# Per-pair score products split into late and early query halves, with score banks, masks and buffers re-laid, and one low-part weight split per pair moved to GpSimd

A Trainium2 kernel in raw Bass, reviewed for correctness before it was run.

## The reference

~~~python
import jax, jax.numpy as jnp
from jax import lax
import numpy as np
D_MODEL = 1024
BATCH = 1
SEQ = 512
DEPTH = 1
CHUNK = 64
RWKV_HEADS = 16
RWKV_HEAD_DIM = 64
RWKV_DIM = RWKV_HEADS * RWKV_HEAD_DIM
DECAY_LORA = 64
ICL_LORA = 64
GATE_LORA = 128
RWKV_COLS = 3 * RWKV_DIM + DECAY_LORA + ICL_LORA + GATE_LORA
RWKV_SPLITS = (RWKV_DIM, 2 * RWKV_DIM, 3 * RWKV_DIM, 3 * RWKV_DIM + DECAY_LORA, 3 * RWKV_DIM + DECAY_LORA + ICL_LORA)
GN_EPS = 64e-5
ATT_HQ = 16
ATT_HKV = 4
ATT_GROUP = ATT_HQ // ATT_HKV
ATT_DH = 64
WINDOW = 128
WINDOW_CHUNKS = WINDOW // CHUNK
Q_COLS = ATT_HQ * ATT_DH
KV_COLS = ATT_HKV * ATT_DH
QKV_COLS = Q_COLS + 2 * KV_COLS
N_BRANCH = 2
GATE_COLS = N_BRANCH * D_MODEL
IN_COLS = RWKV_COLS + QKV_COLS + GATE_COLS
D_FF = 2816
CONV_WIDTH = 3
RMS_EPS = 1e-6
NEG_INF = -1e30
kernel_name = 'hybrid_rwkv7_swa_sink_convffn'
def rmsnorm(x, g):
    xf = x.astype(jnp.float32)
    y = xf * lax.rsqrt(jnp.mean(xf * xf, axis=-1, keepdims=True) + RMS_EPS)
    return (y * g.astype(jnp.float32)).astype(x.dtype)
def token_shift(z):
    return jnp.pad(z[:, :-1], ((0, 0), (1, 0), (0, 0)))
def rwkv7_time_mix(z, mu, w0, w2, a0, a2, g2, k_k, k_a, r_k, lnx_w, lnx_b):
    B, T, _ = z.shape
    f32 = jnp.float32
    z = z + (token_shift(z) - z) * mu
    r, k, v, zw, za, zg = jnp.split(z, RWKV_SPLITS, axis=-1)
    w_log = -jax.nn.softplus(-(w0 + jnp.tanh(zw) @ w2).astype(f32)) - 0.5
    decay = jnp.exp(-jnp.exp(w_log))
    a = jax.nn.sigmoid((a0 + za @ a2).astype(f32))
    g = jax.nn.sigmoid(zg) @ g2
    def heads(t):
        return t.reshape(B, T, RWKV_HEADS, RWKV_HEAD_DIM)
    kf = k.astype(f32)
    kk = heads(kf * k_k.astype(f32))
    kk = kk / jnp.maximum(jnp.sqrt(jnp.sum(kk * kk, axis=-1, keepdims=True)), 1e-12)
    k_mod = kf * (1.0 + (a - 1.0) * k_a.astype(f32))
    rh, wh, kh, vh, ah = heads(r.astype(f32)), heads(decay), heads(k_mod), heads(v.astype(f32)), heads(a)
    def tm(t):
        return jnp.swapaxes(t, 0, 1)
    def step(S, inp):
        r_t, w_t, k_t, v_t, aa_t, bb_t = inp
        sa = jnp.einsum('bhvk,bhk->bhv', S, aa_t)
        S = S * w_t[:, :, None, :] + sa[..., None] * bb_t[:, :, None, :] + v_t[..., None] * k_t[:, :, None, :]
        y_t = jnp.einsum('bhvk,bhk->bhv', S, r_t)
        return S, y_t
    S0 = jnp.zeros((B, RWKV_HEADS, RWKV_HEAD_DIM, RWKV_HEAD_DIM), f32)
    _, y = lax.scan(step, S0, (tm(rh), tm(wh), tm(kh), tm(vh), tm(-kk), tm(kk * ah)))
    y = tm(y)
    mean = jnp.mean(y, axis=-1, keepdims=True)
    var = jnp.mean(jnp.square(y - mean), axis=-1, keepdims=True)
    y = (y - mean) * lax.rsqrt(var + GN_EPS)
    y = y.reshape(B, T, RWKV_DIM) * lnx_w.astype(f32) + lnx_b.astype(f32)
    bonus = jnp.sum(rh * kh * r_k.astype(f32), axis=-1, keepdims=True) * vh
    y = (y + bonus.reshape(B, T, RWKV_DIM)) * g.astype(f32)
    return y.astype(z.dtype)
def window_sink_attention(q, k, v, sink):
    B, T, _ = q.shape
    f32 = jnp.float32
    n_chunks = T // CHUNK
    qb = q.reshape(B, n_chunks, CHUNK, ATT_HKV, ATT_GROUP, ATT_DH).astype(f32)
    kb = k.reshape(B, n_chunks, CHUNK, ATT_HKV, ATT_DH).astype(f32)
    vb = v.reshape(B, n_chunks, CHUNK, ATT_HKV, ATT_DH).astype(f32)
    pad = ((0, 0), (WINDOW_CHUNKS - 1, 0), (0, 0), (0, 0), (0, 0))
    kp = jnp.pad(kb, pad)
    vp = jnp.pad(vb, pad)
    keys = jnp.concatenate([kp[:, i:i + n_chunks] for i in range(WINDOW_CHUNKS)], axis=2)
    vals = jnp.concatenate([vp[:, i:i + n_chunks] for i in range(WINDOW_CHUNKS)], axis=2)
    key_chunk = (jnp.arange(n_chunks)[:, None] - (WINDOW_CHUNKS - 1)
                 + jnp.repeat(jnp.arange(WINDOW_CHUNKS), CHUNK)[None, :])
    valid = key_chunk >= 0
    s = jnp.einsum('bcqhgd,bckhd->bchgqk', qb, keys) * (ATT_DH ** -0.5)
    s = jnp.where(valid[None, :, None, None, None, :], s, NEG_INF)
    sink_logit = jnp.broadcast_to(sink.astype(f32).reshape(ATT_HKV, ATT_GROUP)[None, None, :, :, None, None],
                                  s.shape[:-1] + (1,))
    p = jax.nn.softmax(jnp.concatenate([s, sink_logit], axis=-1), axis=-1)[..., :-1]
    o = jnp.einsum('bchgqk,bckhd->bcqhgd', p, vals)
    return o.reshape(B, T, Q_COLS).astype(q.dtype)
def conv_ffn(h, w_up, conv_w, conv_b, w_down):
    T = h.shape[1]
    u = h @ w_up
    up = jnp.pad(u, ((0, 0), (CONV_WIDTH - 1, 0), (0, 0)))
    c = conv_b + sum(conv_w[i] * up[:, i:i + T] for i in range(CONV_WIDTH))
    gate, val = jnp.split(c, 2, axis=-1)
    return (jax.nn.silu(gate) * val) @ w_down
def setup_inputs(seed: int = 0) -> dict:
    key = jax.random.key(seed)
    ks = jax.random.split(key, 32)
    f32 = jnp.float32
    L = DEPTH
    def nrm(k, shape, scale):
        return jax.random.normal(k, shape, f32) * scale
    return {
        'x': nrm(ks[0], (BATCH, SEQ, D_MODEL), 1.0),
        'norm1_g': 1.0 + nrm(ks[1], (L, D_MODEL), 0.05),
        'w_in': nrm(ks[2], (L, D_MODEL, IN_COLS), D_MODEL ** -0.5),
        'rwkv_mu': jax.random.uniform(ks[3], (L, RWKV_COLS), f32),
        'w0': jax.random.uniform(ks[4], (L, RWKV_DIM), f32, -6.0, 0.0),
        'w2': nrm(ks[5], (L, DECAY_LORA, RWKV_DIM), 0.1),
        'a0': nrm(ks[6], (L, RWKV_DIM), 0.5),
        'a2': nrm(ks[7], (L, ICL_LORA, RWKV_DIM), ICL_LORA ** -0.5),
        'g2': nrm(ks[8], (L, GATE_LORA, RWKV_DIM), GATE_LORA ** -0.5),
        'k_k': 0.85 + nrm(ks[9], (L, RWKV_DIM), 0.05),
        'k_a': 1.0 + nrm(ks[10], (L, RWKV_DIM), 0.05),
        'r_k': nrm(ks[11], (L, RWKV_HEADS, RWKV_HEAD_DIM), 0.1),
        'lnx_w': 1.0 + nrm(ks[12], (L, RWKV_DIM), 0.05),
        'lnx_b': nrm(ks[13], (L, RWKV_DIM), 0.02),
        'b_qkv': nrm(ks[14], (L, QKV_COLS), 0.02),
        'attn_sink': nrm(ks[15], (L, ATT_HQ), 1.0),
        'gate_b': nrm(ks[16], (L, GATE_COLS), 0.1),
        'w_proj_a': nrm(ks[17], (L, RWKV_DIM, D_MODEL), RWKV_DIM ** -0.5),
        'w_proj_b': nrm(ks[18], (L, Q_COLS, D_MODEL), Q_COLS ** -0.5),
        'w_out': nrm(ks[19], (L, D_MODEL, D_MODEL), D_MODEL ** -0.5),
        'norm2_g': 1.0 + nrm(ks[20], (L, D_MODEL), 0.05),
        'w_up': nrm(ks[21], (L, D_MODEL, 2 * D_FF), D_MODEL ** -0.5),
        'conv_w': nrm(ks[22], (L, CONV_WIDTH, 2 * D_FF), CONV_WIDTH ** -0.5),
        'conv_b': nrm(ks[23], (L, 2 * D_FF), 0.02),
        'w_down': nrm(ks[24], (L, D_FF, D_MODEL), D_FF ** -0.5),
        'normf_g': 1.0 + nrm(ks[25], (D_MODEL,), 0.05),
    }
def reference(x, norm1_g, w_in, rwkv_mu, w0, w2, a0, a2, g2, k_k, k_a, r_k, lnx_w, lnx_b,
              b_qkv, attn_sink, gate_b, w_proj_a, w_proj_b, w_out, norm2_g, w_up, conv_w,
              conv_b, w_down, normf_g):
    for l in range(DEPTH):
        h = rmsnorm(x, norm1_g[l])
        z = h @ w_in[l]
        z_rwkv, z_qkv, z_gate = jnp.split(z, (RWKV_COLS, RWKV_COLS + QKV_COLS), axis=-1)
        z_qkv = z_qkv + b_qkv[l]
        q, k, v = jnp.split(z_qkv, (Q_COLS, Q_COLS + KV_COLS), axis=-1)
        gates = jax.nn.sigmoid(z_gate + gate_b[l])
        g_a, g_b = jnp.split(gates, N_BRANCH, axis=-1)
        y_a = rwkv7_time_mix(z_rwkv, rwkv_mu[l], w0[l], w2[l], a0[l], a2[l], g2[l],
                             k_k[l], k_a[l], r_k[l], lnx_w[l], lnx_b[l]) @ w_proj_a[l]
        y_b = window_sink_attention(q, k, v, attn_sink[l]) @ w_proj_b[l]
        x = x + (g_a * y_a + g_b * y_b) @ w_out[l]
        x = x + conv_ffn(rmsnorm(x, norm2_g[l]), w_up[l], conv_w[l], conv_b[l], w_down[l])
    return rmsnorm(x, normf_g)
_drawn_inputs = setup_inputs
def setup_inputs(seed=0):
    import zlib
    import numpy as np
    out = dict(_drawn_inputs(seed))
    spreads = {}
    factors = {'w2': 4.484,
     'k_k': 4.216,
     'k_a': 3.26,
     'lnx_w': 3.757,
     'lnx_b': 8.0,
     'b_qkv': 4.393,
     'attn_sink': 8.0,
     'gate_b': 4.425,
     'conv_b': 4.033}
    for name, (base, spread) in spreads.items():
        noise = np.random.default_rng([zlib.crc32(name.encode()), seed]).standard_normal(out[name].shape)
        drawn = base * np.exp(spread * noise) if base else spread * noise
        out[name] = __import__('jax').numpy.asarray(drawn.astype(out[name].dtype))
    for name, factor in factors.items():
        out[name] = (out[name] * factor).astype(out[name].dtype)
    return out
~~~

## The kernel before

This version passed the check below.

Parts that the change does not touch are left out, as marked.

~~~python
from contextlib import ExitStack, contextmanager
import numpy as np
import concourse.bass as bass
from concourse import mybir
F32 = mybir.dt.float32
F32R = mybir.dt.float32r
F16 = mybir.dt.float16
U32 = mybir.dt.uint32
ALU = mybir.AluOpType
ACT = mybir.ActivationFunctionType
AX = mybir.AxisListType.X
P = 128
T = 512
D = 1024
KT = D // P
NT = T // P
C = 128
HD = 64
PAIRS = 8
DFF = 2816
FT = DFF // P
RW = 3328
QKV = 1536
AC = 64
LEVELS = 7
CHUNK_TILE = (1, 3, 5, 7, 9, 11, 13, 15)
RKV_TILES = 17
RKV_LOOP = RKV_TILES - 1
FILL_BANK = (7, 4, 7)
SCORE_BANK = (0, 1, 2, 3, 4, 5, 0, 1)
WARM = 24
HALF_EXP = float(-0.5 * np.exp(-0.5))
NEG = -1e30
KEY0 = 2 * PAIRS * 2 - 2
RAW, HL = 4, 2
N_AUX, N_QKV, N_RKV, N_GATE, N_PROJ, N_OUT, N_UP = 0, 2, 14, 38, 54, 70, 78
N_FILL = N_RKV + RKV_TILES
FILL_V = N_GATE - N_FILL
N_DOWN = N_UP + 2 * FT
FH = FT // 2
NARROW, WIDE = N_FILL - 3, N_PROJ + 2
EARLY_SUMS = 7
TURN_BANK = (0, 2, 4, 6, 3, 5, 7, 2)
LAST_COLS = (slice(512, 768), slice(768, 1024))
FIRST, SECOND, THIRD, PAIRED = 2, 4, 6, 0
SEAM = 640
PARAMS, N_PAR = {}, 0
# ... lines 48 to 52 left out
PAR_ROWS = (126, 88, 88)
def slot(n):
    return n % 2 if NARROW <= n < WIDE else n % RAW
def rkv_tile(t):
# ... lines 57 to 72 left out
def build(nc, x, norm1_g, w_in, rwkv_mu, w0, w2, a0, a2, g2, k_k, k_a, r_k, lnx_w, lnx_b,
          b_qkv, attn_sink, gate_b, w_proj_a, w_proj_b, w_out, norm2_g, w_up, conv_w,
          conv_b, w_down, normf_g, out):
    with ExitStack() as ctx:
        def sb(name, shape, dt=F32):
            return ctx.enter_context(nc.sbuf_tensor(name, shape, dt))
        def sem(name):
            return ctx.enter_context(nc.semaphore(name))
# ... lines 81 to 108 left out
        K = 1024
# ... lines 110 to 122 left out
        wlo = sb("wlo", [P, HL, KT, P], F32R)
        def over(t, name, shape, past=0):
            return nc.alloc_sbuf_tensor_at(name, shape, F32R, offset=nc.lookup_mloc(t).addr + past)
        lwh = over(raw, "lwh", [P, D], 2 * KT * P * 4)
# ... lines 127 to 131 left out
        gih = over(notfirst, "gih", [P, T])
        def size(shape, dt):
            return (int(np.prod(shape[1:])) * (2 if dt == F16 else 4) + 31) // 32 * 32
        def at(off, name, shape, dt=F32):
            assert off + size(shape, dt) <= arena_bytes, name
            return nc.alloc_sbuf_tensor_at(name, shape, dt, offset=base + off)
        def taker(off, end):
            place = [off]
            def take(name, shape, dt=F32):
                t = at(place[0], name, shape, dt)
                place[0] += size(shape, dt)
# ... lines 143 to 145 left out
        XHL, ZR, QR, KVR = 0, 32 * K, 80 * K, 96 * K
        WR = KVR + 2 * 2 * (T + AC) * 4
# ... lines 148 to 167 left out
        PREP = WR + 15 * K + 128
# ... lines 169 to 188 left out
        n1, v1, n2, yy = (take(name, [P, NT, 2, C], F16) for name in ("n1", "v1", "n2", "yy"))
        take = taker(QR, KVR)
        vp = take("vp", [P, NT, P])
        btok = take("btok", [P, NT, P])
        ktok = take("ktok", [P, NT, P])
        xf = take("xf", [P, NT, 2, C])
        up = take("up", [P, 2, P])
        zp = take("zp", [P, P])
        yrow = take("yrow", [P, P])
        stm = take("stm", [P, 2, P])
        rkones = take("rkones", [P, P])
        brow = take("brow", [P, P])
        lih = take("lih", [P, T], F32R)
        take = taker(KVR, PREP)
        gb = take("gb", [P, NT, 2, 2 * C])
        gst = take("gst", [P, 2, T])
        xx = take("xx", [P, NT, 2, C], F16)
        ysb = take("ysb", [P, T])
        gk = take("gk", [P, NT, 2, 2 * C])
        rkcols = take("rkcols", [P, P // NT])
        yah = at(XHL, "yah", [P, KT, T], F32R)
        yal = at(XHL + 16 * K, "yal", [P, KT, T], F32R)
        ybh = at(ZR + 16 * K, "ybh", [P, KT, T], F32R)
        ybl = at(ZR + 32 * K, "ybl", [P, KT, T], F32R)
        mh = at(ZR, "mh", [P, KT, T], F32R)
        ml = at(QR, "ml", [P, KT, T], F32R)
        gl = at(PREP, "gl", [P, 2, 2, T])
        gs = at(PREP + 12 * K + 32, "gs", [P, 2, 2, T])
        ta = at(KVR + 8 * K, "ta", [P, 2, T])
        who = at(KVR + 12 * K, "who", [P, 2, KT, P], F32R)
        wlo2 = at(KVR, "wlo2", [P, 2, KT, P], F32R)
        ha = at(ZR, "ha", [P, FH, 4, 2 * P])
        hb = at(ZR + 4 * K * FH, "hb", [P, FH, 3, 2 * P])
        HS = ZR + 7 * K * FH
        EARLY = 140 * K + 256
# ... lines 224 to 246 left out
        gates = nc.dram_tensor("gates_scratch", (16, P, T), F32, kind="Internal").ap()
        attn = nc.dram_tensor("attn_scratch", (P, KT, T), F32, kind="Internal").ap()
        key_rows = nc.dram_tensor("key_scratch", (P, P), F32, kind="Internal").ap()
        bonus_rows = nc.dram_tensor("bonus_scratch", (P, P), F32, kind="Internal").ap()
        wsum = nc.dram_tensor("weight_scratch", (FH, P, 4, T), F32, kind="Internal").ap()
        ps = [ctx.enter_context(nc.psum_tensor(f"ps{b}", [P, T], F32)) for b in range(8)]
# ... lines 253 to 397 left out
        out_v = out[0].rearrange("(j p) c -> p j c", p=P)
        def flat(ap):
            return ap.rearrange("p a b -> p (a b)")
        def low_half(t, lv):
            return t.rearrange("p (x b c) -> p x b c", b=2, c=1 << lv)[:, :, 0, :]
        def high_half(t, lv):
            return t.rearrange("p (x b c) -> p x b c", b=2, c=1 << lv)[:, :, 1, :]
        def load_values(n, b, late=False):
            early = NARROW // RAW * 32
            if late or (isinstance(n, int) and n >= WIDE):
# ... lines 408 to 414 left out
        def _(sp):
            def load(n, b, pieces, reuse=3):
                if reuse:
                    sp.wait_ge(w_lo, n - reuse)
                for dst, src in pieces:
                    sp.dma_start(dst, src).then_inc(loaded[b], 16)
# ... lines 421 to 514 left out
        def _(pool):
# ... lines 516 to 617 left out
            def weight_sums(k):
# ... lines 619 to 623 left out
                chain(pool.tensor_tensor(rows[:, 0, 1, :], rows[:, 1, 1, :], rows[:, 0, 1, :],
                                         ALU.subtract))
                pool.dma_start(wsum[k][:, 1], rows[:, 0, 1, :]).then_inc(wsum_stored, 16)
                chain(pool.tensor_tensor(rows[:, 1, 1, :], rows[:, 0, 1, :], rows[:, 0, 0, :],
                                         ALU.add))
                chain(pool.tensor_tensor(rows[:, 1, 0, :], rows[:, 1, 0, :], rows[:, 1, 1, :],
                                         ALU.subtract))
                pool.dma_start(wsum[k][:, 2:4], rows[:, 1]).then_inc(wsum_stored, 16)
            for k in range(3):
                weight_rows(k)
# ... lines 634 to 641 left out
            chain(pool.memset(gb[:, :, :, :], 0.0))
            own = gb[:, :, :, 0:C].rearrange("p j h t -> p (j h) t")
            pool.affine_select(out=own, in_=own, compare_op=ALU.not_equal, fill=-1.0, base=0,
                               pattern=[[0, 2 * NT], [-1, C]], channel_multiplier=1)\
                .then_inc(cleared, 1)
            def by_head(rows, c):
                return rows.rearrange("(j c) t -> c j t", j=NT)[c:c + 1].to_broadcast([HD, NT, P])
            def key_norms_in(n):
                for h in range(2):
                    pool.dma_start(kqn[h * HD:(h + 1) * HD, :].rearrange("p (j t) -> p j t", j=NT),
                                   by_head(key_rows, 2 * n + h)).then_inc(kqn_in, 16)
            def bonus_back(d):
                pool.wait_ge(std_ready, d + 1)
                pool.dma_start(bonus_rows, brow[:, :]).then_inc(brow_stored, 16)
                pool.wait_ge(brow_stored, 16 * (d + 1))
                for h in range(2):
                    pool.dma_start(z[h * HD:(h + 1) * HD, d + 8, :]
                                   .rearrange("p (j t) -> p j t", j=NT),
                                   by_head(bonus_rows, h)).then_inc(bonus_in, 16)
            pool.wait_ge(krow_ready, 1)
            pool.dma_start(key_rows, krow[:, :]).then_inc(krow_stored, 16)
            pool.wait_ge(krow_stored, 16)
            pool.wait_ge(wsum_stored, 48 * EARLY_SUMS)
            key_norms_in(0)
            attention_out(6)
            attention_out(7)
            pool.wait_ge(ops_ready, 1)
            pool.memset(gk[:, :, :, :], 0.0).then_inc(cleared, 1)
            bonus_product(0)
            pool.wait_ge(q_stored, 16 * 8)
            pool.memset(zp[:, :], 0.0).then_inc(cleared, 1)
            key_norms_in(1)
            remainder(0)
            for n in range(1, PAIRS):
                if n == PAIRS - 1:
                    for i in range(3):
                        attention_back(i)
                bonus_product(n)
                if 3 * n - 1 >= FILL_V:
                    gate_out(3 * n - 1 - FILL_V)
                remainder(n)
                bonus_back(n - 1)
                if n < PAIRS - 1:
                    pool.wait_ge(rstd_ps, n)
                    key_norms_in(n + 1)
                pool.wait_ge(bonus_in, 32 * n)
                pool.tensor_tensor(z[:, n + 7, :], z[:, n + 15, :], z[:, n + 7, :], ALU.mult)\
                    .then_inc(product_ready, 1)
                for t in (3 * n, 3 * n + 1):
                    if t >= FILL_V:
                        gate_out(t - FILL_V)
            attention_back(3)
            for u in range(2):
# ... lines 695 to 717 left out
        def _(act):
            chain = Chain(act, act_chain)
            def split(n, b, hb, first=False, late=False):
                act.wait_ge(loaded[b], load_values(n, b, late))
                if not first:
                    act.wait_ge(slot_done, n - 1)
                act.activation(flat(whi[:, hb]), flat(raw[:, b]), ACT.Copy).then_inc(w_hi, 1)
            def split_down(t):
                n, dst, kn = N_DOWN + t, (whi, whx)[t % 4 // 2], KT // 2 if t == 3 * FH else KT
                act.wait_ge(loaded[n % RAW], load_values(n, n % RAW))
                act.wait_ge(slot_done, N_DOWN if t < 4 else n - 3)
                act.activation(flat(dst[:, t % 2, 0:kn]), flat(raw[:, n % RAW, 0:kn]), ACT.Copy)\
                    .then_inc(w_hi, 1)
            def split_a(k):
                act.wait_ge(hsum_ready, k + 1)
# ... lines 733 to 848 left out
            def fill_out(t):
                n, bank = N_FILL + t, FILL_BANK[t % 3]
                if t < FILL_V:
                    keep(z[:, RKV_TILES + t, :], n, bank, RKV_TILES + t)
                    return
                g, u = t - FILL_V, (t - FILL_V) % 2
                if g >= 2:
                    act.wait_ge(gate_stored[u], 16 * (g // 2))
                biased(gst[:, u, :], n, bank, ACT.Identity, par[:, og + g:og + g + 1])
            def weights(n):
                split(n, slot(n), n % HL)
            def token_copies(n):
                if n == 0:
                    act.wait_ge(cleared, 3)
                act.wait_ge(tok_ps, n * 3 + 2)
                act.activation(flat(btok), ps[3][:, :], ACT.Copy).then_inc(tok_ready, 1)
                act.wait_ge(tok_ps, n * 3 + 3)
                act.activation(flat(ktok), ps[1][:, :], ACT.Copy).then_inc(tok_ready, 1)
            def score_copy(n):
                act.wait_ge(g_ready, n * 8 + 4)
                act.activation(n1[:, :, :, :], gb[:, :, :, 0:C], ACT.Copy).then_inc(n1_ready, 1)
            def hi_part(dst, src, i):
                act.activation(flat(dst[:, 2 * i:2 * i + 2]), flat(src[:, 2 * i:2 * i + 2]),
                               ACT.Copy).then_inc(yh_ready, 1)
            def group(t, g):
                return t[:, 2 * g:2 * g + 2].rearrange("p j h t -> p (j h t)")
            def factor_high(dst, src):
                act.activation(dst[:, :], src[:, :], ACT.Copy).then_inc(factor_hi, 1)
            def invert(n, d, following):
                def transposed(lv):
                    for g in range(2):
                        act.wait_ge(x_ps, n * (2 * LEVELS - 2) + (2 * lv + g - 1))
                        dst = high_half(group(xx, g), lv)
                        src = high_half(ps[2 * g + 1][:, :], lv)
                        act.activation(dst, src, ACT.Copy).then_inc(x_ready, 1)
# ... lines 884 to 932 left out
            for t in range(RKV_LOOP):
                if t in CHUNK_TILE:
# ... lines 935 to 940 left out
                    if c == 6:
                        act.wait_ge(w_lo, NARROW)
                        factor_high(gwh, g2s)
                        factor_high(lwh, lora)
# ... lines 945 to 985 left out
            act.wait_ge(pair_done, PAIRS - 1)
            act.activation(flat(ybh[:, 6:8]), flat(q67), ACT.Copy).then_inc(yh_ready, 1)
            act.activation(yah[:, 6, :], z[:, 6, :], ACT.Copy).then_inc(yh_ready, 1)
            norm_square(PAIRS - 1)
            deviation(PAIRS - 1, 4)
            act.wait_ge(gate_in[0], 32)
            act.activation(flat(gs[:, 0]), flat(gl[:, 0]), ACT.Sigmoid).then_inc(gate_ready, 1)
            weights(N_PROJ + 2)
            act.wait_ge(pair_done, PAIRS)
# ... lines 995 to 1011 left out
            def split_out(n, dst, done):
                b = n % RAW
                act.wait_ge(loaded[b], load_values(n, b))
                if done:
                    act.wait_ge(slot_done, done)
                act.activation(flat(dst[:, n % 2]), flat(raw[:, b]), ACT.Copy).then_inc(w_hi, 1)
            def normed(m):
                act.wait_ge(xn_ps, m + 1)
# ... lines 1020 to 1122 left out
        def _(dve):
            chain = Chain(dve, dve_chain)
            def split(n, b, hb, lo=wlo, hi=whi):
                dve.wait_ge(w_hi, n + 1)
                dve.tensor_tensor(flat(lo[:, hb]), flat(raw[:, b]), flat(hi[:, hb]).bitcast(F32),
                                  ALU.subtract).then_inc(w_lo, 1)
            def lo_part(dst, src, hi, s, k):
                dve.tensor_tensor(dst, src, hi.bitcast(F32), ALU.subtract).then_inc(s, k)
            for i, (lo, hi) in enumerate(((0, 2), (2, 3), (3, 4))):
                dve.wait_ge(x_sq, i + 1)
# ... lines 1133 to 1190 left out
            def decays(n):
# ... lines 1192 to 1195 left out
                dve.tensor_tensor(chunks(t0[:, :]), chunks(wcum[:, :]),
                                  chunks(wcum[:, :])[:, :, C // 2 - 1:C // 2].to_broadcast(
                                      [P, NT, C]), ALU.subtract).then_inc(rel_ready, 1)
            def prepare(n):
                r_p, k_p = tile(n), tile(n + 8)
# ... lines 1201 to 1231 left out
            def value_tokens(n):
                if n == 0:
                    dve.wait_ge(cleared, 3)
                dve.wait_ge(tok_ps, n * 3 + 1)
                chain(dve.tensor_reduce(vsum[:, :], ps[2][:, :].rearrange("p (u v) -> p u v", v=HD), AX,
                                        ALU.add))
                dve.scalar_tensor_tensor(vp[:, :, :].rearrange("p j (h v) -> p (j h) v", v=HD),
                                         vsum[:, :].unsqueeze(2).to_broadcast([P, 2 * NT, HD]),
                                         -1.0 / HD,
                                         ps[2][:, :].rearrange("p (u v) -> p u v", v=HD), ALU.mult,
                                         ALU.add).then_inc(vp_ready, 1)
            def spread(dst, src):
                return dve.tensor_copy(dst[:, :].rearrange("p (u v) -> p u v", v=HD),
                                       src[:, :].unsqueeze(2).to_broadcast([P, 2 * NT, HD]))
            def by_token(t):
                return t.rearrange("p (j h) -> p j h", j=NT)[:, :, 0:2]
            def key_factors():
                dve.wait_ge(norm_ready, 1)
                chain(dve.tensor_scalar(krow[:, :], krow[:, :], 1e-12, None, ALU.max))
                dve.reciprocal(krow[:, :], krow[:, :]).then_inc(krow_ready, 1)
            def deviations(d):
                dve.wait_ge(std_ps, d + 1)
                chain(dve.reciprocal(by_token(ystd[:, :]), by_token(ps[6][:, P:2 * P])))
                spread(ysq, ystd).then_inc(vex_ready, 1)
            def masked(n, f):
                j0, h = (f % 4) // 2 * 2, f % 2
                dst = (gb, gk)[f // 4][:, j0:j0 + 2, h, :]
                if n == 0:
                    dve.wait_ge(cleared, 1 + f // 4)
                dve.wait_ge(g_ps, n * 8 + f + 1)
                dve.memset(carrier[:, f:f + 1], 0.0)
                dve.copy_predicated(dst, causal[:, :].bitcast(U32).unsqueeze(1)
                                    .to_broadcast([P, 2, 2 * C]),
                                    ps[SCORE_BANK[f]][:, :].rearrange("p (j t) -> p j t", j=2))\
                    .then_inc(g_ready, 1)
            def add_bonus(d):
                dve.wait_ge(bonus_ps, 1)
                chain(dve.tensor_tensor(bp[:, :], tile(d + 16), ps[2][:, :], ALU.mult))
            def scaled_output(d):
                dve.wait_ge(rstd_ps, d + 1)
                dve.wait_ge(y_scaled, d + 1)
                chain(dve.tensor_tensor(ysb[:, :], ysb[:, :], ps[6][:, :], ALU.mult))
            def with_bonus(d):
                dve.wait_ge(product_ready, d + 1)
                chain(dve.scalar_tensor_tensor(ysb[:, :], ysb[:, :], pcol("lb", d), tile(d + 8),
                                               ALU.add, ALU.add))
            def gated(d):
                dve.wait_ge(gmul_ps, d + 1)
                dve.tensor_tensor(tile(d), ysb[:, :], ps[5][:, :], ALU.mult)\
                    .then_inc(pair_done, 1)
            def weights(n):
                split(n, slot(n), n % HL)
            def factor_low(dst, src, hi, order):
                dve.wait_ge(factor_hi, order)
                lo_part(dst[:, :], src[:, :], hi[:, :], factor_lo, 1)
            def weights_half(n, half):
                ks = slice(half * KT // 2, (half + 1) * KT // 2)
                if half == 0:
                    dve.wait_ge(w_hi, n + 1)
                last = dve.tensor_tensor(flat(wlo[:, n % HL, ks]), flat(raw[:, slot(n), ks]),
                                         flat(whi[:, n % HL, ks]).bitcast(F32), ALU.subtract)
                last.then_inc((w_half, w_lo)[half], 1)
            def fill_low(t):
                if t < FILL_V:
                    shift(z[:, RKV_TILES + t, :], N_FILL + t, FILL_BANK[t % 3], RKV_TILES + t)
            def invert(n, d, following):
# ... lines 1298 to 1303 left out
                for lv in range(LEVELS):
                    for g in range(2):
                        dve.wait_ge(v_ps, n * (2 * LEVELS) + (2 * lv + g + 1))
                        vg = v1[:, 2 * g:2 * g + 2].rearrange("p j h t -> p (j h t)")
                        if lv == 0:
                            yg = yy[:, 2 * g:2 * g + 2].rearrange("p j h t -> p (j h) t")
                            mask = level_mask[:, 0, :].unsqueeze(1).to_broadcast([P, 4, C])
                            dve.tensor_tensor(yg, ps[2 * g][:, :].rearrange("p (u t) -> p u t", t=C),
                                              mask, ALU.mult).then_inc(y_start, 1)
                            continue
                        n_b, m = C >> (lv + 1), 1 << lv
                        mask = low_half(level_mask[:, lv, :], lv).unsqueeze(1)\
                            .to_broadcast([P, 4, n_b, m])
                        by_unit = [low_half(t, lv).rearrange("p (u x) c -> p u x c", u=4)
                                   for t in (vg, ps[2 * g][:, :])]
                        dve.tensor_tensor(by_unit[0], by_unit[1], mask, ALU.mult)\
                            .then_inc(v_ready, 1)
                    if lv == 6:
                        fill_low(3 * n)
                    if lv in (4, 5):
                        weights_half(N_FILL + 3 * n + 2, lv - 4)
                    if lv:
                        for g in range(2):
                            yg = low_half(yy[:, 2 * g:2 * g + 2].rearrange("p j h t -> p (j h t)"),
                                          lv)
                            dve.wait_ge(y_ps, n * (2 * LEVELS - 2) + (2 * lv - 1 + g))
                            dve.tensor_tensor(yg, low_half(ps[2 * g][:, :], lv), yg, ALU.add)\
                                .then_inc(y_ready[g], 1)
                    if lv in (1, 2):
                        weights_half(N_FILL + 3 * n + 1, lv - 1)
                    if lv == 3:
                        if d is not None:
                            scaled_output(d)
                        else:
                            shift(z[:, 7, :], N_FILL - 1, 6, 7)
                    if lv == 4:
                        if d is None:
                            factor_low(lil, lora_in, lih, 4)
                        else:
                            with_bonus(d)
                    if lv == 5 and d is not None:
                        gated(d)
                    if lv == 6:
                        fill_low(3 * n + 1)
                if following:
# ... lines 1349 to 1415 left out
                    decays(0)
                if t < RKV_LOOP - 1:
                    rkv(t)
            t = RKV_LOOP - 1
            n = N_RKV + t
            dve.wait_ge(lora_ps, 2)
            factor_low(lwl, lora, lwh, 2)
            factor_low(gil, lora_g_in, gih, 3)
            for piece in prep[:6]:
                piece()
            shift(z[:, rkv_tile(t), :], n, t % 2, rkv_tile(t))
            for piece in prep[6:]:
                piece()
            attention_copy(7)
            weights(n + 2)
            for f in range(8):
                masked(0, f)
            value_tokens(0)
            invert(0, None, True)
            for n in range(1, PAIRS):
                key, rates, factor, modified, removed, a_tilde, r_tilde, b_hat, k_hat = prepare(n)
                scan(n - 1, {("first",): [key], (0, "u"): [rates], (0, "s"): [factor],
                             (1, "u"): [modified], (1, "s"): [removed], (2, "u"): [a_tilde],
                             (2, "s"): [r_tilde], (3, "z"): [b_hat], (3, "u"): [k_hat]})
                weights(N_FILL + 3 * n)
                fill_low(3 * n - 1)
                for f in range(6):
                    masked(n, f)
                deviations(n - 1)
                for f in range(6, 8):
                    masked(n, f)
                value_tokens(n)
                invert(n, n - 1, n < PAIRS - 1)
            def gated_bonus(d):
                dve.wait_ge(gmul_ps, d + 1)
                dve.scalar_tensor_tensor(bp[:, :], bp[:, :], pcol("lb", d), ps[3][:, :],
                                         ALU.add, ALU.mult)
            def last_output(d):
                dve.wait_ge(y_scaled, d + 1)
                chain(dve.tensor_tensor(ysb[:, :], ysb[:, :], ps[3][:, :], ALU.mult))
                dve.wait_ge(rstd_ps, d + 1)
                chain(dve.tensor_tensor(ysb[:, :], ysb[:, :], ps[6][:, :], ALU.mult))
                dve.tensor_tensor(tile(d), ysb[:, :], bp[:, :], ALU.add).then_inc(pair_done, 1)
            def y_lo_of(dst, src, hi, order):
                dve.wait_ge(yh_ready, order + 1)
                lo_part(dst, src, hi, yl_ready, 1)
            scan(PAIRS - 1, {("first",): [lambda: weights(N_PROJ + 1)],
                             (0, "u"): [lambda: add_bonus(PAIRS - 1)],
                             (3, "z"): [lambda: gated_bonus(PAIRS - 1)],
# ... lines 1465 to 1511 left out
            def normed_low(m):
                dve.wait_ge(xnh_ready, m + 1)
                dve.scalar_tensor_tensor(xnl[:, m, :], ps[TURN_BANK[m]][:, :],
                                         col["gn2"][:, m:m + 1], xnh[:, m, :].bitcast(F32),
                                         ALU.mult, ALU.subtract).then_inc(xnl_ready, 1)
            for k in range(2, KT):
                n = N_OUT + k
# ... lines 1519 to 1548 left out
            def split_down(t):
                n, kn = N_DOWN + t, KT // 2 if t == 3 * FH else KT
                hi, lo = ((whi, wlo), (whx, wlx))[t % 4 // 2]
                dve.wait_ge(w_hi, n + 1)
                dve.tensor_tensor(flat(lo[:, t % 2, 0:kn]), flat(raw[:, n % RAW, 0:kn]),
                                  flat(hi[:, t % 2, 0:kn]).bitcast(F32), ALU.subtract)\
                    .then_inc(w_lo, 1)
            def sums(i, second):
                at_ = bass.ds(i, 1)
# ... lines 1558 to 1563 left out
                else:
                    chain(dve.tensor_tensor(a[2], a[1], a[0], ALU.subtract))
                    dve.tensor_tensor(b[2], b[0], a[2], ALU.subtract).then_inc(hsum_ready, 1)
            def up_tiles(i, last=False, before=None):
                for u in range(4):
# ... lines 1569 to 1711 left out
        def _(pe):
            class Tile:
# ... lines 1714 to 1716 left out
                def __call__(self, count):
                    n, hb, o = self.n, self.n % HL, ps[self.bank][:, :]
                    for _ in range(count):
# ... lines 1720 to 1722 left out
                        if k == (KT // 2 if self.half else 0):
                            pe.wait_ge(w_lo, n + 1)
                        if k == 0:
                            pe.wait_ge(ps_free, self.free)
# ... lines 1727 to 1733 left out
            class Split:
# ... lines 1735 to 1737 left out
                def high(self, count):
                    o, hi = ps[self.bank][:, :], self.src[0]
                    for _ in range(count):
                        k, part = divmod(self.m, 2)
                        if self.m == 0:
                            pe.wait_ge(w_lo, self.n + 1)
                            pe.wait_ge(ps_free, self.free)
                        if part == 0:
# ... lines 1746 to 1754 left out
            def product(n, hb, bank, hi, lo, kn=KT, first=True, last=True, tile_n=None, ready=None):
                pe.wait_ge(w_lo, n + 1)
                if first and tile_n is not None:
                    pe.wait_ge(ps_free, tile_n - 1)
# ... lines 1759 to 1768 left out
            pe.wait_ge(g1_in, 16)
            pe.transpose(ps[7][:, 0:KT], rows[0:KT, 0, :], ident[0:KT, 0:KT]).then_inc(par_t, 1)
            for _ in range(WARM):
                pe.transpose(ps[6][:, 0:P], ident[:, :], ident[:, :])
# ... lines 1773 to 1792 left out
            ins.then_inc(par_t, 1)
            pe.wait_ge(w_hi, 2)
            for k in range(KT):
                for part in (xh, xl):
                    pe.matmul(ps[1][:, :], whi[:, 1, k, :], part[:, k, :],
                              start=k == 0 and part is xh, stop=False)
            pe.wait_ge(w_lo, 2)
            for k in range(KT):
                ins = pe.matmul(ps[1][:, :], wlo[:, 1, k, :], xh[:, k, :], start=False,
# ... lines 1802 to 1889 left out
                if bank == 6:
                    pe.wait_ge(y_scaled, d + 1)
                last = by_row(bank, ysq, meancols[:, :])
                if d < PAIRS - 1:
                    pe.wait_ge(rk_product, d + 1)
                    pe.wait_ge(rk_ready, d + 1)
                    last = by_row(6, z[:, d + 8, :], rkcols[:, :], P)
                last.then_inc(var_ps, 1)
            def turned_var(d):
                pe.wait_ge(std_ready, d + 1)
                pe.transpose(ps[6][:, P:2 * P], yrow[:, :], ident[:, :]).then_inc(std_ps, 1)
            def scores(n, d, fill):
                pe.wait_ge(ops_ready, n + 1)
                if n == 0:
                    pe.wait_ge(ps_free, N_FILL - 1)
                for f in range(0, 8, 2):
                    src, j0 = (bp, kp)[f // 4], f % 4
                    if f == 6:
                        pe.wait_ge(g_ready, n * 8 + 2)
                    for j in range(j0, j0 + 2):
                        for h in range(2):
                            hs = slice(h * HD, (h + 1) * HD)
                            ins = pe.matmul(ps[SCORE_BANK[f + h]][:, (j - j0) * 2 * C:
                                                                  (j - j0 + 1) * 2 * C],
                                            src[hs, j * C:(j + 1) * C], ar[hs, 1 - n % 2, j, :],
                                            start=True, stop=True)
                            if j > j0:
                                ins.then_inc(g_ps, 1)
                if d is not None:
                    norm_var(d)
                fill("scores")
                if d is not None:
                    turned_var(d)
                pe.wait_ge(g_ready, n * 8 + 3)
                turned(2, z[:, n + 16, :]).then_inc(tok_ps, 1)
                pe.wait_ge(g_ready, n * 8 + 4)
                turned(3, bp).then_inc(tok_ps, 1)
                if d is not None:
                    deviations(d)
                fill("centred")
                pe.wait_ge(g_ready, n * 8 + 8)
                turned(1, kp).then_inc(tok_ps, 1)
            halves = [slice(h * HD, (h + 1) * HD) for h in range(2)]
            def invert(n, d, following, fill):
                def y_written(g, lv):
                    if lv == 1:
                        pe.wait_ge(y_start, n * 2 + g + 1)
                    else:
                        pe.wait_ge(y_ready[g], n * (LEVELS - 1) + (lv - 1))
                def transposed(g, lv):
                    for u in range(4):
                        j, h = 2 * g + u // 2, u % 2
                        o, i = ps[2 * g + 1][:, u * C:(u + 1) * C], ident16[:, :]
                        o, i = high_half(o, lv), high_half(i, lv)
                        ins = pe.matmul(o, yy[:, j, h, :], i, start=True, stop=True)
                    return ins
                pe.wait_ge(n1_ready, n + 1)
                for lv in range(LEVELS):
# ... lines 1948 to 1987 left out
                    if lv == 6 and following:
                        if d is not None:
                            pe.wait_ge(pair_done, n)
                        else:
                            pe.wait_ge(ps_free, N_FILL)
                            pe.wait_ge(factor_lo, 4)
                        small_products(n + 1)
                    fill((lv, "update"))
                pe.wait_ge(n2_ready, n + 1)
                for g in range(2):
# ... lines 1998 to 2004 left out
                    ins.then_inc(r_ps, 1)
                pe.wait_ge(ps_free, N_FILL + 3 * n + 2)
                for hs, h in zip(halves, range(2)):
                    for qs in halves:
# ... lines 2009 to 2077 left out
            SLOT_A = {"scores": 1, "centred": 1, "tokens": 1, (0, "masks"): 2, (1, "masks"): 1,
                      (1, "update"): 1, (2, "masks"): 1}
            SLOT_C = {(2, "update"): 1, (3, "masks"): 1, (4, "masks"): 1, (4, "update"): 1,
                      (5, "masks"): 2, (5, "update"): 1, (6, "masks"): 1}
            SLOT_B = {"remainder": 2, "inverse": 2, (1, "state"): 1, (2, "state"): 1,
                      (3, "state"): 1, "output": 1}
            FILL = {**SLOT_A, **SLOT_C, **SLOT_B}
            FILL_FIRST = {**FILL, "centred": 2, (3, "update"): 1}
            FILL_LAST = {"tokens": 1, (0, "masks"): 2, (1, "masks"): 1, (1, "update"): 1,
# ... lines 2087 to 2089 left out
            class Filler:
# ... lines 2091 to 2104 left out
                def __call__(self, count):
                    for _ in range(count):
                        if self.tile and self.tile.k == KT:
                            self.following()
                        if self.tile:
                            self.tile(1)
# ... lines 2111 to 2203 left out
            for k in range(KT - 2):
                pe.wait_ge(w_lo, N_OUT + k + 1)
                pe.wait_ge(ml_ready, k + 1)
                for j in (1, 2, 3, 0):
# ... lines 2208 to 2211 left out
                ins.then_inc(slot_done, 1)
            pe.wait_ge(w_lo, N_OUT + KT)
            pe.wait_ge(ml_ready, KT)
            for half in range(2):
# ... lines 2216 to 2264 left out
            for k in range(FH):
                for side in range(2):
                    t = 2 * k + side
                    pe.wait_ge(w_lo, N_DOWN + t + 1)
                    pe.wait_ge(hs_lo, k + 1)
                    for wcol, hcol, bank in (((0, 0, FIRST), (1, 3, SECOND)),
# ... lines 2271 to 2279 left out
            for k in range(FH):
                t = 2 * FH + k
                pe.wait_ge(w_lo, N_DOWN + t + 1)
                pe.wait_ge(hb_lo, k + 1)
                for side, bank in enumerate((FIRST, SECOND)):
# ... lines 2285 to 2297 left out
            for m in range(4):
                pe.wait_ge(w_lo, N_DOWN + 3 * FH + m + 1)
                for half in range(2):
                    if m == 0:
# ... lines 2302 to 2304 left out
            for half in range(2):
                for m in (4, 5):
                    if half == 0:
                        pe.wait_ge(w_lo, N_DOWN + 3 * FH + m + 1)
                    ins = third(m, half, stop=m == 5)
                ins.then_inc(y_done, 1)
_INS = ["x", "norm1_g", "w_in", "rwkv_mu", "w0", "w2", "a0", "a2", "g2", "k_k", "k_a", "r_k",
        "lnx_w", "lnx_b", "b_qkv", "attn_sink", "gate_b", "w_proj_a", "w_proj_b", "w_out",
        "norm2_g", "w_up", "conv_w", "conv_b", "w_down", "normf_g"]
def kernel(**inputs):
# ... lines 2315 to 2318 left out
    for name in _INS:
        a = np.ascontiguousarray(inputs[name])
        arrays[f"in_{name}"] = a
        args.append(nc.dram_tensor(f"in_{name}", a.shape, mybir.dt.from_np(a.dtype),
                                   kind="ExternalInput").ap())
    args.append(nc.dram_tensor("out", (1, T, D), F32, kind="ExternalOutput").ap())
# ... lines 2325 to 2327 left out
~~~

## The change

Within each 128-token chunk, queries in the first half can only see keys in the first half, so the 64×64 block of first-half queries against second-half keys need not be computed. The score products become a "late" set (all keys, second-half queries) in banks 2 to 5 and an "early" set (first-half keys and queries) packed into banks 0 and 1, with chunk parity on the two partition halves. `gb` and `gk` are made adjacent so that one view, `gg`, lets a single predicated copy serve both. To take more work off VectorE, the low half of every third filler weight tile is computed on GpSimd, in order on `w_lo`.

~~~diff
--- before.py
+++ after.py
@@ -26,9 +26,10 @@
 CHUNK_TILE = (1, 3, 5, 7, 9, 11, 13, 15)
 RKV_TILES = 17
 RKV_LOOP = RKV_TILES - 1
 FILL_BANK = (7, 4, 7)
-SCORE_BANK = (0, 1, 2, 3, 4, 5, 0, 1)
+LATE_BANK = ((2, 3), (4, 5))
+EARLY_BANK = (0, 1)
 WARM = 24
 HALF_EXP = float(-0.5 * np.exp(-0.5))
 NEG = -1e30
 KEY0 = 2 * PAIRS * 2 - 2
@@ -200,12 +201,13 @@
         brow = take("brow", [P, P])
         lih = take("lih", [P, T], F32R)
         take = taker(KVR, PREP)
         gb = take("gb", [P, NT, 2, 2 * C])
+        gk = take("gk", [P, NT, 2, 2 * C])
+        gg = at(KVR, "gg", [P, NT, 2, 2, 2, C])
         gst = take("gst", [P, 2, T])
         xx = take("xx", [P, NT, 2, C], F16)
         ysb = take("ysb", [P, T])
-        gk = take("gk", [P, NT, 2, 2 * C])
         rkcols = take("rkcols", [P, P // NT])
         yah = at(XHL, "yah", [P, KT, T], F32R)
         yal = at(XHL + 16 * K, "yal", [P, KT, T], F32R)
         ybh = at(ZR + 16 * K, "ybh", [P, KT, T], F32R)
@@ -657,8 +659,13 @@
                 for h in range(2):
                     pool.dma_start(z[h * HD:(h + 1) * HD, d + 8, :]
                                    .rearrange("p (j t) -> p j t", j=NT),
                                    by_head(bonus_rows, h)).then_inc(bonus_in, 16)
+            def low_weights(n):
+                pool.wait_ge(w_hi, n + 1)
+                pool.wait_ge(w_lo, n)
+                pool.tensor_tensor(flat(wlo[:, n % HL]), flat(raw[:, slot(n)]),
+                                   flat(whi[:, n % HL]).bitcast(F32), ALU.subtract).then_inc(w_lo, 1)
             pool.wait_ge(krow_ready, 1)
             pool.dma_start(key_rows, krow[:, :]).then_inc(krow_stored, 16)
             pool.wait_ge(krow_stored, 16)
             pool.wait_ge(wsum_stored, 48 * EARLY_SUMS)
@@ -675,8 +682,9 @@
             for n in range(1, PAIRS):
                 if n == PAIRS - 1:
                     for i in range(3):
                         attention_back(i)
+                low_weights(N_FILL + 3 * n)
                 bonus_product(n)
                 if 3 * n - 1 >= FILL_V:
                     gate_out(3 * n - 1 - FILL_V)
                 remainder(n)
@@ -864,9 +872,9 @@
                 act.activation(flat(btok), ps[3][:, :], ACT.Copy).then_inc(tok_ready, 1)
                 act.wait_ge(tok_ps, n * 3 + 3)
                 act.activation(flat(ktok), ps[1][:, :], ACT.Copy).then_inc(tok_ready, 1)
             def score_copy(n):
-                act.wait_ge(g_ready, n * 8 + 4)
+                act.wait_ge(g_ready, n * 8 + 6)
                 act.activation(n1[:, :, :, :], gb[:, :, :, 0:C], ACT.Copy).then_inc(n1_ready, 1)
             def hi_part(dst, src, i):
                 act.activation(flat(dst[:, 2 * i:2 * i + 2]), flat(src[:, 2 * i:2 * i + 2]),
                                ACT.Copy).then_inc(yh_ready, 1)
@@ -1252,19 +1260,40 @@
             def deviations(d):
                 dve.wait_ge(std_ps, d + 1)
                 chain(dve.reciprocal(by_token(ystd[:, :]), by_token(ps[6][:, P:2 * P])))
                 spread(ysq, ystd).then_inc(vex_ready, 1)
-            def masked(n, f):
-                j0, h = (f % 4) // 2 * 2, f % 2
-                dst = (gb, gk)[f // 4][:, j0:j0 + 2, h, :]
+            def two_parts(t, ts):
+                return t.rearrange("p (q t) -> p q t", q=2)[:, :, ts]
+            def predicated(dst, mask, scores, f):
+                dve.memset(carrier[:, f:f + 1], 0.0)
+                dve.copy_predicated(dst, mask.bitcast(U32).unsqueeze(1)
+                                    .to_broadcast([mask.shape[0], NT, 2, C // 2]), scores)\
+                    .then_inc(g_ready, 1)
+            def late_masked(n, i, h):
+                f = 6 * i + h
                 if n == 0:
-                    dve.wait_ge(cleared, 1 + f // 4)
+                    dve.wait_ge(cleared, 1 + i)
                 dve.wait_ge(g_ps, n * 8 + f + 1)
-                dve.memset(carrier[:, f:f + 1], 0.0)
-                dve.copy_predicated(dst, causal[:, :].bitcast(U32).unsqueeze(1)
-                                    .to_broadcast([P, 2, 2 * C]),
-                                    ps[SCORE_BANK[f]][:, :].rearrange("p (j t) -> p j t", j=2))\
-                    .then_inc(g_ready, 1)
+                predicated((gb, gk)[i][:, :, h, :].rearrange("p j (q t) -> p j q t", q=2)
+                           [:, :, :, C // 2:], two_parts(causal[:, :], slice(C // 2, C)),
+                           ps[LATE_BANK[i][h]][:, :].rearrange("p (j q t) -> p j q t", j=NT, q=2), f)
+            def early_masked(n, h, e):
+                if n == 0:
+                    dve.wait_ge(cleared, 2)
+                dve.wait_ge(g_ps, n * 8 + 6)
+                predicated(gg[0:HD, :, e, h, :, 0:C // 2],
+                           two_parts(causal[0:HD, :], slice(0, C // 2)),
+                           ps[EARLY_BANK[h]][e * HD:(e + 1) * HD, :]
+                           .rearrange("p (x q t) -> p x q t", x=NT, q=2), 2 + 2 * h + e)
+            def masked(n, i):
+                if i:
+                    late_masked(n, 1, i - 1)
+                    return
+                for h in range(2):
+                    late_masked(n, 0, h)
+                for h in range(2):
+                    for e in range(2):
+                        early_masked(n, h, e)
             def add_bonus(d):
                 dve.wait_ge(bonus_ps, 1)
                 chain(dve.tensor_tensor(bp[:, :], tile(d + 16), ps[2][:, :], ALU.mult))
             def scaled_output(d):
@@ -1329,8 +1358,10 @@
                             dve.wait_ge(y_ps, n * (2 * LEVELS - 2) + (2 * lv - 1 + g))
                             dve.tensor_tensor(yg, low_half(ps[2 * g][:, :], lv), yg, ALU.add)\
                                 .then_inc(y_ready[g], 1)
                     if lv in (1, 2):
+                        if lv == 1 and n:
+                            dve.wait_ge(w_lo, N_FILL + 3 * n + 1)
                         weights_half(N_FILL + 3 * n + 1, lv - 1)
                     if lv == 3:
                         if d is not None:
                             scaled_output(d)
@@ -1427,24 +1458,22 @@
             for piece in prep[6:]:
                 piece()
             attention_copy(7)
             weights(n + 2)
-            for f in range(8):
-                masked(0, f)
+            for i in range(3):
+                masked(0, i)
             value_tokens(0)
             invert(0, None, True)
             for n in range(1, PAIRS):
                 key, rates, factor, modified, removed, a_tilde, r_tilde, b_hat, k_hat = prepare(n)
                 scan(n - 1, {("first",): [key], (0, "u"): [rates], (0, "s"): [factor],
                              (1, "u"): [modified], (1, "s"): [removed], (2, "u"): [a_tilde],
                              (2, "s"): [r_tilde], (3, "z"): [b_hat], (3, "u"): [k_hat]})
-                weights(N_FILL + 3 * n)
                 fill_low(3 * n - 1)
-                for f in range(6):
-                    masked(n, f)
+                masked(n, 0)
                 deviations(n - 1)
-                for f in range(6, 8):
-                    masked(n, f)
+                for i in range(1, 3):
+                    masked(n, i)
                 value_tokens(n)
                 invert(n, n - 1, n < PAIRS - 1)
             def gated_bonus(d):
                 dve.wait_ge(gmul_ps, d + 1)
@@ -1901,34 +1930,48 @@
             def scores(n, d, fill):
                 pe.wait_ge(ops_ready, n + 1)
                 if n == 0:
                     pe.wait_ge(ps_free, N_FILL - 1)
-                for f in range(0, 8, 2):
-                    src, j0 = (bp, kp)[f // 4], f % 4
-                    if f == 6:
-                        pe.wait_ge(g_ready, n * 8 + 2)
-                    for j in range(j0, j0 + 2):
-                        for h in range(2):
-                            hs = slice(h * HD, (h + 1) * HD)
-                            ins = pe.matmul(ps[SCORE_BANK[f + h]][:, (j - j0) * 2 * C:
-                                                                  (j - j0 + 1) * 2 * C],
-                                            src[hs, j * C:(j + 1) * C], ar[hs, 1 - n % 2, j, :],
+                rows = [slice(h * HD, (h + 1) * HD) for h in range(2)]
+                def both(hs, j, ts):
+                    return ar[hs, 1 - n % 2, j, :].rearrange("p (q t) -> p q t", q=2)[:, :, ts]
+                def late(i):
+                    src = (bp, kp)[i]
+                    for j in range(NT):
+                        for h, hs in enumerate(rows):
+                            ins = pe.matmul(ps[LATE_BANK[i][h]][:, j * C:(j + 1) * C]
+                                            .rearrange("p (q t) -> p q t", q=2),
+                                            src[hs, j * C:(j + 1) * C], both(hs, j, slice(HD, C)),
                                             start=True, stop=True)
-                            if j > j0:
+                            if j == NT - 1:
                                 ins.then_inc(g_ps, 1)
+                late(0)
+                for i, src in enumerate((bp, kp)):
+                    for jj in range(2):
+                        o = (2 * i + jj) * C
+                        for e in range(2):
+                            j = 2 * jj + e
+                            for h, hs in enumerate(rows):
+                                ins = pe.matmul(ps[EARLY_BANK[h]][e * HD:(e + 1) * HD, o:o + C]
+                                                .rearrange("p (q t) -> p q t", q=2),
+                                                src[hs, j * C:j * C + HD], both(hs, j, slice(0, HD)),
+                                                start=True, stop=True)
+                                if i and jj:
+                                    ins.then_inc(g_ps, 1)
+                late(1)
                 if d is not None:
                     norm_var(d)
                 fill("scores")
                 if d is not None:
                     turned_var(d)
-                pe.wait_ge(g_ready, n * 8 + 3)
+                pe.wait_ge(g_ready, n * 8 + 1)
                 turned(2, z[:, n + 16, :]).then_inc(tok_ps, 1)
-                pe.wait_ge(g_ready, n * 8 + 4)
+                pe.wait_ge(g_ready, n * 8 + 2)
                 turned(3, bp).then_inc(tok_ps, 1)
                 if d is not None:
                     deviations(d)
                 fill("centred")
-                pe.wait_ge(g_ready, n * 8 + 8)
+                pe.wait_ge(g_ready, n * 8 + 6)
                 turned(1, kp).then_inc(tok_ps, 1)
             halves = [slice(h * HD, (h + 1) * HD) for h in range(2)]
             def invert(n, d, following, fill):
                 def y_written(g, lv):
~~~

## The check

The check is the build for the chip, then a run in the instruction-level simulator with its race detector on. The run must end, and the outputs must be finite and agree with the reference within bounds. The ways it can end:

A. it passes
B. a data race: two accesses to the same memory (SBUF, PSUM or DRAM) that nothing orders, a PSUM bank conflict among them
C. a semaphore race: a wait that different increments can meet, or an increment or clear that is not ordered with a wait and can change what the wait sees
D. deadlock or hang: instructions wait on each other for ever, whether the build finds the cycle, the simulator stops, or the run times out
E. NaN or inf turns up in an output or on the way
F. wrong values: finite, but they differ from the reference by more than the check allows
G. a read of memory that was never written or still holds another tile's data, or an access out of bounds
H. the build refuses the kernel: no space, an operand or instruction that the hardware rules do not allow, or a check of the builder such as low-precision accumulation
I. the chip stops the program with an error

## The review, before the run

**Layout of `gg`.** `gb` and `gk` are 8 KiB each and now adjacent at `KVR`. Element (i, j, h, q, t) lies at 2048i + 512j + 256h + 128q + t. With j = 2·jj + e and x = 2i + jj this is 1024x + 512e + 256h + 128q + t, which are the strides of `[P, NT, 2, 2, 2, C]`. PE writes column `o = (2 * i + jj) * C` on partitions e·64, and the mask reads `(x q t)` on the same half. The early matmuls fill all 512 columns of both halves, so nothing unwritten is read. The late columns `j*C + q*64 + t` match as well. The skipped block (s ≥ 64, t < 64) was masked before and keeps its memset zero.

**Score semaphores.** `g_ps` gets 2 increments from `late(0)`, 4 from `if i and jj`, and 2 from `late(1)`, 8 per pair. The waits are n*8+1, +2, +6, +7 and +8, in that order. `g_ready` follows the mask order 2 + 4 + 2. `turned(2)` needs bank 2 (+1), `turned(3)` bank 3 (+2), and `turned(1)` bank 1 (+6). `score_copy` needs all of `gb`, complete at +6.

**Banks 4 and 5, and `gk`.** PE no longer waits for +8 directly. `value_tokens` follows the last masks in VectorE order. `vp_ready` or `y_start` should therefore order PE's later `gk` reads and bank 4/5 writes after those masks. Filler bank 4 starts no earlier than `(2, "update")`, after PE has waited on `y_start`. The bank 5 gate product is not shown; `gated` reads it at level 5.

**PE tiling.** Head h is the row group and always has its own bank, so two row tiles never share a bank. The two column tiles of an early bank use disjoint partitions. Each product is a complete start/stop group.

**Predicated copies.** Every operand has three free dimensions. For e = 1 the PSUM source starts at partition 64 while destination and mask start at 0. The only SBUF input shown, the mask, starts with the destination, and only one input is in PSUM.

**`w_lo` from two engines.** The pool waits for `w_hi` n+1 and `w_lo` n before it increments. At pair 1 it waits for 34 and makes 35; VectorE then waits for `N_FILL + 3 + 1` = 35 before the next half tile. The increments are totally ordered. `wlo[n%2]` is free because the ACT split waited for `slot_done` n-1. The SP load of tile n+2 waits for `w_lo` n+1, which is the pool's own increment.

**Deadlock.** Pool work ahead of `low_weights` in trip n belongs to trip n-1: the bonus product, the remainder, the bonus of pair n-2, the key norms of pair n behind their `rstd_ps` wait, and gates up to tile 3n-2. These finish before scores(n) needs the tile. Trip 7 also has `attention_back(0..2)` first. Its waits are hidden, but the place fits the pool's own last read of value tile 21.

**Moved buffers.** This deserves the least trust, because several aliased lifetimes are in hidden lines.
- The `gk` memset now covers KVR+8K to 16K, the K/V tail and 7 KiB of `WR`, earlier than `gst` and `ysb` used to. It follows `attention_out(7)` and `ops_ready`, so attention temporaries should be dead.
- `xx` is first written after `score_copy`, hence after `cleared` reached 2.
- `ta` now lies on `gk`. By its name it holds gated projection output, which follows PE's scan.
- `who` now lies on `gst`. Gates are reloaded (`gate_in`) from what was stored, well before the output weights.

**Build.** The last `wlo` question is a float32r output from a GpSimd `tensor_tensor`. The operands otherwise match the VectorE form, and nothing in the pages forbids it. The two visible uses of `SCORE_BANK` are both replaced.

**Numerics.** The same dot products and masks are used, so the values do not change.

A 0.79, B 0.07, C 0.02, D 0.03, E 0.01, F 0.03, G 0.01, H 0.04, I 0.00

Forecast: A

## The result

The version read memory that it had not written, or went out of bounds.

~~~text
RuntimeError: Attempt to read data for sbuf tensor gb_109 (id: 98) accessed memory that's potentially conflicting with
  - gg_111 (line 138, 
~~~

## The repair

A later version passed the same check. Against the failing version:

~~~diff
--- before.py
+++ after.py
@@ -195,21 +195,21 @@
         xf = take("xf", [P, NT, 2, C])
         up = take("up", [P, 2, P])
         zp = take("zp", [P, P])
         yrow = take("yrow", [P, P])
         stm = take("stm", [P, 2, P])
         rkones = take("rkones", [P, P])
         brow = take("brow", [P, P])
         lih = take("lih", [P, T], F32R)
         take = taker(KVR, PREP)
-        gb = take("gb", [P, NT, 2, 2 * C])
-        gk = take("gk", [P, NT, 2, 2 * C])
-        gg = at(KVR, "gg", [P, NT, 2, 2, 2, C])
+        gg = take("gg", [P, NT, 2, 2, 2, C])
+        gb, gk = (gg[:, 2 * i:2 * i + 2].rearrange("p x e h q t -> p (x e) h (q t)")
+                  for i in range(2))
         gst = take("gst", [P, 2, T])
         xx = take("xx", [P, NT, 2, C], F16)
         ysb = take("ysb", [P, T])
         rkcols = take("rkcols", [P, P // NT])
         yah = at(XHL, "yah", [P, KT, T], F32R)
         yal = at(XHL + 16 * K, "yal", [P, KT, T], F32R)
         ybh = at(ZR + 16 * K, "ybh", [P, KT, T], F32R)
         ybl = at(ZR + 32 * K, "ybl", [P, KT, T], F32R)
         mh = at(ZR, "mh", [P, KT, T], F32R)
~~~

## Why

**The fault.** The change gives one stretch of SBUF three separate tensors. `gb = take("gb", [P, NT, 2, 2 * C])` and `gk = take("gk", [P, NT, 2, 2 * C])` fill 8 KiB each per partition from `KVR`. Then `gg = at(KVR, "gg", [P, NT, 2, 2, 2, C])` makes a third tensor over the same 16 KiB. `take` and `at` both end in `alloc_sbuf_tensor_at`, so the simulator sees three independent owners, not one buffer with two views.

Here the simulator refused a read of bytes that belong to another tensor than the one named in the read. Overlap alone does not trigger this: the earlier version is full of `at(...)` overlays and passed. What is new is writing through one name and reading the same live bytes through another.

**Order of events, pair 0.**
1. GpSimd clears `gb` and `gk` through their own names. Its `affine_select` also reads `gb`, but nothing has been written through `gg` yet.
2. VectorE runs `masked(0, 0)`. The two `late_masked` copies write the second-half queries through `gb`.
3. The four `early_masked` copies then write `gg[0:HD, :, e, h, :, 0:C // 2]`. With x = 0 and 1 these are bytes of `gb`; with x = 2 and 3 they are bytes of `gk`. They now belong to `gg`.
4. At `g_ready` 6, ScalarE runs `score_copy(0)`, which reads `gb[:, :, :, 0:C]`. For partitions 0 to 63 and columns 0 to 63 of each chunk and head, the last copies onto those bytes, wherever the mask let them write, went through `gg`.

The message says the same: a read for `gb_109` meets memory conflicting with `gg_111`. Its line 138 is the return statement of `at` in the new file, so it names where `gg` was allocated and not the instruction that read.

**The repair.** `gg = take("gg", ...)` is now the only allocation. `gb` and `gk` become `gg[:, 2 * i:2 * i + 2].rearrange("p x e h q t -> p (x e) h (q t)")`. The strides are 1024, 512, 256, 128 and 1, so (x e) merges to a chunk step of 512 and (q t) to a run of 256. Every element of `gb` and `gk` stays at the address it had. `gg` takes 16 KiB, the sum of the two old tensors, so `gst` and all later buffers stay in place too.

All the lines of the repair serve this one purpose. They change no address, instruction or semaphore. They cure the declared ownership, because writer and reader now name the same tensor. They do not change which bytes move or when, and the repaired version passed the whole check, race detector included. By this check, the bytes and their order were therefore already sound.

**Not settled.** The tool text is cut off, so further conflicting tensors may have been listed. It does not name the refused instruction. `score_copy(0)` is the first read of `gb` after the `gg` writes in the lines shown.

## On a chip

Only the checker should object. The Trainium skill's SBUF page says that an operand reaches the engine as a start address and step/count pairs, so tensor names do not survive, and the repair leaves addresses and order as they were. No run on a chip is shown.

## The review in hindsight

The step that went wrong is "Layout of `gg`". It proved that `gg` and `gb`/`gk` agree element by element and took matching addresses to be enough. It did not ask which tensor the simulator would hold as owner of the bytes.

The shown code answers that: `at(KVR, "gg", ...)` is a fresh allocation, `early_masked` writes through `gg`, and `score_copy` reads through `gb`. That is a live handover between names, unlike an overlay whose earlier tenant is dead.

"Moved buffers. This deserves the least trust" did look at aliasing, but only at lifetimes partly in lines left out. It passed over the one new alias whose writer and reader were both printed, and G got 0.01.

The address arithmetic, the `g_ready`/`g_ps` counts and the shared `w_lo` ordering fit the result: the repair leaves all of them unchanged and passes.

## What to carry to other kernels

When a change gives a second shape to a live buffer, check whether it is a view of the same tensor or a new allocation at the same address. For each overlapping allocation, list the name of the last writer and the name of the next reader; the simulator can refuse the read if they differ, even when addresses and semaphores are right. Allocate once in the finest shape and derive the other shapes by slicing and `rearrange`.
